# A change to a kernel

A Trainium2 kernel in raw Bass. Each change is traced through the code before it is run; then its result is given, and at the end why.

## The inputs

From the reference program:

~~~python
D_MODEL = 1024
BATCH = 1
SEQ = 512
DEPTH = 2
N_ATTN_HEADS = 4
QK_NOPE_DIM = 128
QK_ROPE_DIM = 64
QK_HEAD_DIM = QK_NOPE_DIM + QK_ROPE_DIM
V_HEAD_DIM = 128
Q_RANK = 256
KV_RANK = 128
ATTN_WIDTH = N_ATTN_HEADS * V_HEAD_DIM
ROPE_THETA = 10000.0
Q_BLOCK = 128
CONV_CH = 512
CONV_WIDTH = 31
CONV_PAD = CONV_WIDTH // 2
D_MIX = ATTN_WIDTH + CONV_CH
IN_WIDTH = Q_RANK + KV_RANK + QK_ROPE_DIM + 2 * CONV_CH
N_EXPERTS = 16
CAPACITY_FACTOR = 2
EXPERT_FF = 1024
N_MOD = 6
EPS = 1e-6
DEPTH_2 = 1
N_MEM = 256
CHUNK = 128
A_GROUPS = 8
A_WIDTH = 1024
A_GROUP_DIM = A_WIDTH // A_GROUPS
B_HEADS = 10
B_WIDTH = 1280
B_HEAD_DIM = B_WIDTH // B_HEADS
CONV_WIDTH_2 = 4
LRU_C = 8.0
C_HEADS = 4
C_HEAD_DIM = 256
C_WIDTH = C_HEADS * C_HEAD_DIM
N_BRANCH = 3
IN_WIDTH_2 = 2 * A_WIDTH + 2 * B_WIDTH + C_WIDTH + N_BRANCH * D_MODEL
SPLIT_POINTS = (A_WIDTH, 2 * A_WIDTH, 2 * A_WIDTH + B_WIDTH, 2 * A_WIDTH + 2 * B_WIDTH,
                2 * A_WIDTH + 2 * B_WIDTH + C_WIDTH)
def setup_inputs(seed=0):
    out = dict(first_inputs(seed))
    for name, value in second_inputs(seed + 1).items():
        if name != "x":
            out[name + "_2"] = value
    return out
def setup_inputs(seed=0):
    import zlib
    import numpy as np
    out = dict(_drawn_inputs(seed))
    spreads = {}
    factors = {'q_latent_g': 8.0,
     'kv_latent_g': 3.834,
     'q_head_g': 7.658,
     'k_head_g': 7.41,
     'conv_b': 5.205,
     'conv_norm_b': 8.0}
    for name, (base, spread) in spreads.items():
        noise = np.random.default_rng([zlib.crc32(name.encode()), seed]).standard_normal(out[name].shape)
        drawn = base * np.exp(spread * noise) if base else spread * noise
        out[name] = __import__('jax').numpy.asarray(drawn.astype(out[name].dtype))
    for name, factor in factors.items():
        out[name] = (out[name] * factor).astype(out[name].dtype)
    return out
~~~

## The kernel

This version passes the check below. Parts that the changes do not touch are left out, as marked.

~~~python
import math
from contextlib import ExitStack
import concourse.bass as bass
from concourse import mybir
F32 = mybir.dt.float32
I32 = mybir.dt.int32
ALU = mybir.AluOpType
ACT = mybir.ActivationFunctionType
AX_X = mybir.AxisListType.X
P = 128
D = 1024
KT = D // P
S = 512
TT = S // P
DEPTH = 2
N_MOD = 6
HEADS, NOPE, ROPE, VD = 4, 128, 64, 128
QK = NOPE + ROPE
Q_RANK, KV_RANK = 256, 128
CONV_CH, TAPS = 512, 31
CT = CONV_CH // P
PAD = TAPS // 2
YW = S + 2 * PAD
EXPERTS, CAP = 16, 64
PAIRS = EXPERTS // 2
# ... lines 26 to 28 left out
HALF = 512
# ... lines 30 to 35 left out
TWO_PI_C = 2 * PI - TWO_PI_A - TWO_PI_B
ROUND = 1.5 * 2.0 ** 23
# ... lines 38 to 43 stand in the diff
    def __init__(self, engine, semaphore):
        self.engine, self.semaphore, self.count = engine, semaphore, 0
# ... lines 46 to 48 left out
    def settle(self):
        self.engine.wait_ge(self.semaphore, self.count)
def input_columns():
    first = Q_RANK + KV_RANK + ROPE
    return [c0 + c * P for c in range(CT) for c0 in (first + CONV_CH, first)] + [0, P, Q_RANK, Q_RANK + KV_RANK]
def input_weights(region, i):
    if i < 2 * CT:
        at = (i + 8) % 12 * KT * P
        return region[:, at:at + KT * P].rearrange("p (k n) -> p k n", k=KT)
    first = Q_RANK + KV_RANK + ROPE
# ... lines 59 to 64 stand in the diff
    return region[:, 0:TT * D].rearrange("p (k n) -> p k n", k=KT)
def ada_landed(c, n):
# ... lines 67 to 70 left out
def load_rows(sp, A, M, n, ahead):
    rowsA, rowsB = vector_rows(M)
    def at(name):
        return A[name][bass.ds(n, 1)]
    row = 0
# ... lines 76 to 81 left out
    for r, name in ((QRG, "q_head_g"), (KRG, "k_head_g")):
        sp.dma_start(rowsA[r:r + 1, :].rearrange("p (a n) -> p a n", a=2),
                     at(name)[:, NOPE:QK].unsqueeze(1).to_broadcast([1, 2, ROPE])).then_inc(ahead["rows"], 16)
    sp.dma_start(rowsB[0:TAPS * CT, :], at("conv_w").rearrange("a t (c p) -> (a t c) p", p=P)).then_inc(ahead["rows"], 16)
def load_ada(sp, A, M, n, c, ahead):
    w_ada = A["w_ada"][bass.ds(n, 1)].rearrange("a (k p) n -> p (a k) n", p=P)
    sp.dma_start(ada_place(M, c), w_ada[:, :, HALF * c:HALF * (c + 1)]).then_inc(ahead["ada"][c], 16)
def load_input(sp, A, M, n, ahead):
# ... lines 90 to 97 stand in the diff
    c_rows, ones = M["one_hot_T"][:, 0:P], M["ones"]
    tables = M["ring"][:, TT * D + S:TT * D + 3 * S]
    cos, sin = tables[:, 0:S], tables[:, S:2 * S]
    pos_i = M["ring"][:, TT * D:TT * D + S].bitcast(I32)
# ... lines 102 to 104 left out
        sem(n) for n in ("x_turned", "c_turned", "x_kept", "c_act", "ones_set"))
    angle_ready, p_step, p_act = sem("angle_ready"), sem("p_step"), sem("p_act")
    with nc.Block() as block:
        @block.sync
        def _(sp):
            sp.dma_start(const[:], A["const"]).then_inc(const_in, 16)
            sp.dma_start(pos_i, A["positions"].to_broadcast([P, S])).then_inc(pos_in, 16)
            sp.dma_start(c_rows[0:KT, :], A["c"].rearrange("a (t p) -> (a t) p", p=P)).then_inc(c_in, 16)
            for t in range(TT):
                sp.dma_start(x_tok[:, t], A["x"][0, t * P:(t + 1) * P]).then_inc(x_in[t], 16)
# ... lines 115 to 121 stand in the diff
        def _(pe):
            pe.wait_ge(const_in, 16)
            pe.wait_ge(c_in, 16)
            pe.transpose(ps[:, 7, 0:KT], c_rows[0:KT, :], ident[0:KT, 0:KT]).then_inc(c_turned, 1)
# ... lines 126 to 172 left out
def layer(nc, A, sem, M, l, ahead):
    ps, const, xT, ring, scr = M["ps"], M["const"], M["xT"], M["ring"], M["scr"]
    ident, rot = const[:, C_IDENT:C_IDENT + P], const[:, C_ROT:C_ROT + P]
    eps = const[:, C_EPS6:C_EPS6 + 1]
    slot_row, slot_col = const[:, C_SLOT:C_SLOT + P], const[:, C_PSLOT:C_PSLOT + 1]
    ones = M["ones"]
    pair = const[:, C_PAIR:C_PAIR + 3 * GROUP // 2]
    cos, sin = ring[:, TABLES:TABLES + S], ring[:, TABLES + S:TABLES + 2 * S]
    hy, h_tok, one_hot_T = M["hy"], M["h_tok"], M["one_hot_T"]
# ... lines 182 to 185 left out
    vec, convw, mod, smod = (M[n] for n in ("vec", "convw", "mod", "smod"))
    CHUNK = TT * D
    ada = [ada_place(M, i) for i in ADA_PLACES]
# ... lines 189 to 194 left out
    first = Q_RANK + KV_RANK + ROPE
    in_cols = input_columns()
    IN_TILES = len(in_cols)
    w_in, w_in_low = ([input_weights(M[n], i) for i in range(IN_TILES)] for n in ("ring", "ring_r"))
# ... lines 199 to 206 left out
    chunk = [ring[:, i * CHUNK:(i + 1) * CHUNK].rearrange("p (k n) -> p k n", k=4) for i in range(6)]
# ... lines 208 to 217 left out
    sqs, acc, sig, krg = cut(one_hot_T, 0, 11), cut(one_hot_T, 11, 4), one_hot_T[:, 15 * HALF:16 * HALF], M["krg"]
# ... lines 219 to 224 left out
    root, head_rms, kd = M["krg"][:, 0:P], rin[:, 2, :], rin[:, 3, :]
# ... lines 226 to 236 left out
    rowsT_done, vec_ready, ada_in = sem("rowsT_done"), sem("vec_ready"), ahead["ada"]
# ... lines 238 to 241 left out
        sem(n) for n in ("w_in_split", "w_in_ready", "h_split", "h_low_ready", "prod_ready", "prod_used", "w_out_split", "w_out_ready", "mix_split", "mix_ready"))
# ... lines 243 to 246 left out
        sem(n) for n in ("qk_mm", "qk_ev", "rot_mm", "roped", "head_ss", "head_root", "head_cols", "kd_ready", "kb_mm", "qk_ready"))
    s_done, nm_ready, exp_done, prob_ready, t_done, pt_ev, pv_done, pv_ev = (
        sem(n) for n in ("s_done", "nm_ready", "exp_done", "prob_ready", "t_done", "pt_ev", "pv_done", "pv_ev"))
    conv_dve, cmean, cdev, csq, cvar, croot, cinv, cbc, cnorm, cmix = (
        sem(n) for n in ("conv_dve", "cmean", "cdev", "csq", "cvar", "croot", "cinv", "cbc", "cnorm", "cmix"))
    wout_done, x1_ready = sem("wout_done"), sem("x1_ready")
    r_mm, rT_kept, r_done, r_sub, r_exp, aff_ready, affT_done, htok_mm, htok_ev, rank_ready, rankT_done = (
        sem(n) for n in ("r_mm", "rT_kept", "r_done", "r_sub", "r_exp", "aff_ready", "affT_done", "htok_mm", "htok_ev", "rank_ready", "rankT_done"))
    chunk_in, early_in = [sem(f"chunk_in{i}") for i in range(6)], [sem(f"early_in{i}") for i in range(EARLY)]
    xe_kept, xeT_mm = sem("xe_kept"), sem("xeT_mm")
    chunk_used, s_built, xe_mm, xe_ready, st_mm, st_free, sg_ready, hid_ready, hidT_mm, hidT_ready, ye_free = (
        sem(n) for n in ("chunk_used", "s_built", "xe_mm", "xe_ready", "st_mm", "st_free", "sg_ready", "hid_ready", "hidT_mm", "hidT_ready", "ye_free"))
    ye_hi_ready, ye_lo_ready, out_done, x2_ready = (sem(n) for n in ("ye_hi_ready", "ye_lo_ready", "out_done", "x2_ready"))
# ... lines 260 to 267 left out
    def at(name):
        return A[name][bass.ds(l, 1)]
    with nc.Block() as block:
        @block.sync
        def _(sp):
            w_ada = at("w_ada").rearrange("a (k p) n -> p (a k) n", p=P)
            w = at("w_in").rearrange("a (k p) n -> p (a k) n", p=P)
            def ada_chunk(c):
# ... lines 276 to 281 stand in the diff
                    for i in (2 * piece, 2 * piece + 1):
                        sp.dma_start(w_in[i], w[:, :, in_cols[i]:in_cols[i] + P]).then_inc(w_in_in[piece], 16)
                else:
                    sp.wait_ge(ahead["tables"], 16)
                    sp.dma_start(ring[:, CHUNK:CHUNK + KT * first].rearrange("p (k n) -> p k n", k=KT), w[:, :, 0:first]).then_inc(w_in_in[piece], 16)
# ... lines 287 to 320 left out
            with sp.If(l < DEPTH - 1):
                after, used = (l + 1) % DEPTH, 6 * EXPERTS
                for c in range(3):
                    sp.wait_ge(chunk_used, used - (5 - c))
# ... lines 325 to 332 stand in the diff
            pool.memset(w_r[:, :, EXPERTS:GROUP], 0.0)
# ... lines 334 to 336 left out
            for c, taps in POOL_TAPS.items():
# ... lines 338 to 355 left out
        def _(pe):
            def grouped_sum(bank, col, x, start, stop):
                for g in range(TT):
                    mm = pe.matmul(ps[GROUP * g:GROUP * (g + 1), bank, col:col + P], ones[:, 0:GROUP], x[:, g * P:(g + 1) * P], start=start, stop=stop)
                return mm
            def broadcast(bank, x):
                for g in range(TT):
                    first = ident[:, GROUP * g:GROUP * g + 1].to_broadcast([P, P])
# ... lines 364 to 635 left out
            expert(EXPERTS - 2, False)
            pe.wait_ge(xe_ready, EXPERTS)
# ... lines 638 to 643 stand in the diff
                for kt in range(KT):
# ... lines 645 to 648 left out
                    act.activation(scr[:, kt % 4, :], xT[:, kt, :], ACT.Square).then_inc(n_sq, 1)
                act.wait_ge(n_ss, KT * (k + 1))
                act.activation(root, ps[:, 6 - 6 * k, 0:P], ACT.Sqrt, bias=eps, scale=1.0 / D).then_inc(n_root, 1)
            def modulate(k, shift):
                for kt in range(KT):
                    act.wait_ge(n_xn, KT * k + kt + 1)
                    act.activation(hT[:, kt, :], hT[:, kt, :], ACT.Identity, bias=mod[:, shift + kt:shift + kt + 1],
                                   scale=smod[:, KT * k + kt:KT * k + kt + 1]).then_inc(h_ready, 1)
# ... lines 657 to 662 stand in the diff
                if c >= 4:
                    act.wait_ge(ada_cols, c - 3)
                act.activation(ada_row[c % 4], ps[:, bank, 0:P], ACT.Copy).then_inc(ada_rows, 1)
            def w_in_split_tile(i):
                if i in (0, 2):
                    act.wait_ge(ahead["w_in"][i // 2], 32 * (l + 1))
# ... lines 669 to 677 left out
            def conv_products():
                n = 0
                for c, taps in POOL_TAPS.items():
                    for t in range(taps):
                        w, src = convw[:, t * CT + c:t * CT + c + 1], ypad[:, c, t:t + S]
# ... lines 683 to 723 left out
            for i in range(14):
                act.wait_ge(qk_mm, i + 1)
                src = ps[:, i % 6, :]
# ... lines 727 to 821 left out
        def _(dve):
# ... lines 823 to 1005 left out
            def pair_of_experts(n, first, last):
                for r in range(2):
# ... lines 1008 to 1010 left out
                    rows = slice(CAP * r, CAP * (r + 1))
# ... lines 1012 to 1025 left out
def memory(nc, ctx):
    M = dict(ps=ctx.enter_context(nc.psum_tensor("ps", [P, 8, 512], F32)))
    with nc.sbuf_tensor("xT_r", [P, KT, S], FR) as rounded:
        M["xT_r"] = rounded
    for name, shape in dict(xT=[P, KT, S], const=[P, C_ALL], ones=[P, P]).items():
        M[name] = ctx.enter_context(nc.sbuf_tensor(name, shape, F32))
    return M
def memory1(nc, ctx, M):
    M = dict(M)
    shared = dict(hy=[P, 2 * KT * S], h_tok=[P, TT * D], one_hot_T=[P, EXPERTS * S], ring=[P, 6 * TT * D])
    with ExitStack() as rounded:
        halves = dict(ring=[P, 3 * TT * D], ring2=[P, 3 * TT * D])
        for name, shape in {**shared, **halves}.items():
            M[name + "_r"] = rounded.enter_context(nc.sbuf_tensor(name + "_r", shape, FR))
    for name, shape in dict(
        **shared, scr=[P, 4, S],
        krg=[P, S], c_col=[P, KT], vec=[P, NVEC], convw=[P, TAPS * CT],
        mod=[P, N_MOD * KT], smod=[P, 2 * KT], stat=[P, 112],
        lg=[P, TT, EXPERTS], aff=[P, TT, EXPERTS], rankT=[P, TT, EXPERTS], top8=[EXPERTS, 8],
        sel_e=[EXPERTS, P], gcol=[P, 1],
    ).items():
        M[name] = ctx.enter_context(nc.sbuf_tensor(name, shape, F32))
# ... lines 1048 to 1050 left out
GROUPS_A = 8
B_W, B_HEADS, TAPS_B = 1280, 10, 4
C_HEADS, C_DIM = 4, 256
A_W, C_W = 1024, C_HEADS * C_DIM
# ... lines 1055 to 1057 left out
LRU_C = 8.0
Z_U, Z_V, Z_X, Z_G, Z_Q, Z_M = 0, A_W, 2 * A_W, 2 * A_W + B_W, 2 * A_W + 2 * B_W, 2 * A_W + 2 * B_W + C_W
SLOTS, SLOT = 4, KT * 2 * P
O_BANKS = (2, 3, 4, 5, 6, 7, 1, 0)
V_SLOTS, U_SLOTS = (1, 2, 3, 4), (5, 6, 7, 8)
GROUP_CHUNKS = 3 * PER_GROUP
AHEAD = 2
# ... lines 1065 to 1071 stand in the diff
    flat, u, v, ob, wT, vec, lru = (M[n] for n in ("tmp", "u", "v", "ob", "wT", "vec2", "lru"))
    tmp = flat[:, 0:10 * S].rearrange("p (k n) -> p k n", k=10)
    y, small = M["y"], M["small"]
    raw, w_low, w_high = ([M[name][:, i * SLOT:(i + 1) * SLOT] for i in range(SLOTS)] for name in ("raw", "raw_r", "w_high"))
    x_high, x_low = M["x_high"], M["xT_r"]
    act_high, u_low, ob_low, y_low, v_high = M["act_high"], M["u_r"], M["ob_r"], M["y_r"], M["v_r"]
    y_high = v_high[:].rearrange("p (k n) -> p k n", k=KT)
# ... lines 1079 to 1085 stand in the diff
    bv_row, lvg_row, lvb_row, bs_row = (row_in_y[:, i * D:(i + 1) * D] for i in range(4))
    w_s = ob[:, 0:GROUPS_A // 2, 2 * P:4 * P].rearrange("p a (b s) -> p a b s", b=2)
    spatial_out = [row_in_y[:, i * S:(i + 1) * S] for i in range(2)]
    padded = S + TAPS_B - 1
# ... lines 1090 to 1092 left out
    gate_sg = [tmp[:, 8 + i, :] for i in range(2)]
    mem_tok = flat[:, 0:MT * D].rearrange("p (t d) -> p t d", t=MT)
    memT = flat[:, 2048:2048 + KT * MEM].rearrange("p (k m) -> p k m", k=KT)
    kT = v[:, 0:KT * MEM].rearrange("p (k m) -> p k m", k=KT)
    vm = v[:, 2048:2048 + MT * C_W].rearrange("p (t d) -> p t d", t=MT)
# ... lines 1098 to 1106 stand in the diff
    l_inv, l_bc = sem("l_inv"), sem("l_bc")
    l_sum, l_dev, l_sq, l_ss, l_root, l_norm, l_ready = (sem(n) for n in ("l_sum", "l_dev", "l_sq", "l_ss", "l_root", "l_norm", "l_ready"))
    bz_mm, bz_ev, xc_ready, bg_mm, bg_ev, at_ready, m2_ready, mult_ready, ob_ready, lru_ready, pads_zero = (
        sem(n) for n in ("bz_mm", "bz_ev", "xc_ready", "bg_mm", "bg_ev", "at_ready", "m2_ready", "mult_ready", "ob_ready", "lru_ready", "pads_zero"))
    lru_exp = sem("lru_exp")
    ws_turned, ws_kept, wT_ready = sem("ws_turned"), sem("ws_kept"), sem("wT_ready")
    v_mm, v_biased, v_gelu, v_var, v_root, v_ready, u_mm, u_ready, sp_mm, oa_ready = (
        sem(n) for n in ("v_mm", "v_biased", "v_gelu", "v_var", "v_root", "v_ready", "u_mm", "u_ready", "sp_mm", "oa_ready"))
    mz_mm, m_mm, m_sg, m_y, zc_kept = sem("mz_mm"), sem("m_mm"), sem("m_sg"), sem("m_y"), sem("zc_kept")
    mem_var, mem_root, mem_norm, memT_mm, memT_ready, kv_mm, kv_ready, q_mm, q_ready = (
        sem(n) for n in ("mem_var", "mem_root", "mem_norm", "memT_mm", "memT_ready", "kv_mm", "kv_ready", "q_mm", "q_ready"))
    cs_done, cnm_ready, cexp_done, cdiag_ready, ct_done, cpt_ev, cpv_done, oc_ready = (
        sem(n) for n in ("cs_done", "cnm_ready", "cexp_done", "cdiag_ready", "ct_done", "cpt_ev", "cpv_done", "oc_ready"))
    ax_ready, wo_mm, wo_used = sem("ax_ready"), sem("wo_mm"), sem("wo_used")
    d2_step, a2_step = sem("d2_step"), sem("a2_step")
    def cols(name, c0, n=2 * P):
# ... lines 1123 to 1129 stand in the diff
        last_use.append((used, count))
    CH_H, CH_V, CH_U = {}, {}, {}
    for h in range(B_HEADS):
        CH_H[h] = len(chunks)
        chunk(two("w_in_2", Z_X, B_W, h * P), bz_mm, 2 * h + 2)
# ... lines 1135 to 1164 left out
    for n in range(4):
        chunk(cols("w_o_2", 2 * P * n), wo_mm, 2 * n + 2)
    CH_E = len(chunks)
    def slot_of(tensors, i):
# ... lines 1169 to 1193 stand in the diff
                else:
                    for a in range(2):
                        sp.dma_start(dst[:, :, a * P:(a + 1) * P], src[:, :, a, :]).then_inc(slot_in[i % SLOTS], 16)
        @block.gpsimd
        def _(pool):
            for i in range(2):
                zero = pool.memset(xpad[i][:, 0:TAPS_B - 1], 0.0)
            zero.then_inc(pads_zero, 1)
            for dst, src in ((bv_row, A["b_in_2"][:, Z_V:Z_V + A_W]), (lvg_row, A["ln_v_g_2"]), (lvb_row, A["ln_v_b_2"]),
                             (bs_row, A["b_s_2"].rearrange("a g t -> a (g t)"))):
                pool.dma_start(dst, src.to_broadcast([P, D])).then_inc(bc_in, 16)
# ... lines 1205 to 1215 stand in the diff
                for n, (s_high, s_low, m_high, m_low) in enumerate(terms):
# ... lines 1217 to 1230 left out
            def turn_vectors():
                pe.wait_ge(rows_in2, 16 * 15)
                pe.transpose(ps[:, 6, 0:NV1], rows1[0:NV1, :], ident[0:NV1, 0:NV1]).then_inc(rows_turned, 1)
                pe.transpose(ps[:, 7, 0:NV2 - NV1], rows2[0:NV2 - NV1, :], ident[0:NV2 - NV1, 0:NV2 - NV1]).then_inc(rows_turned, 1)
            def norm_sum(x, kt):
                return pe.matmul(ps[:, 0, :], ones[:], x[:, kt, :], start=(kt == 0), stop=(kt == KT - 1))
            def layer_norm(k, x):
                for kt in range(KT):
                    pe.wait_ge(l_sq, KT * k + kt + 1)
# ... lines 1240 to 1256 stand in the diff
                i = 2 * h + part
# ... lines 1258 to 1266 left out
            def v_tiles(n):
                pe.wait_ge(w_ready, CH_V[n] + 1)
                h, l = slot_of(w_high, CH_V[n]), slot_of(w_low, CH_V[n])
                for t in range(TT):
                    i, rows = TT * n + t, slice(t * P, (t + 1) * P)
# ... lines 1272 to 1355 left out
            for i in range(KT + 4 * MT):
# ... lines 1357 to 1364 left out
                else:
                    c, t = CH_K + 4 + (i - KT) // MT, (i - KT) % MT
                    pe.wait_ge(w_ready, c + 1)
                    h, l, rows = slot_of(w_high, c), slot_of(w_low, c), slice(t * P, (t + 1) * P)
# ... lines 1369 to 1420 left out
        def _(act):
            step = Steps(act, a2_step)
            for a in range(GROUPS_A // 2):
                act.dma_start(w_s[:, a], A["w_s_2"][0, 2 * a:2 * a + 2].rearrange("g t s -> t g s")).then_inc(ws_in, 16)
            act.dma_start(w_a, A["w_a_2"][0].rearrange("h i j -> i h j")).then_inc(wab_in, 16)
            act.dma_start(w_x, A["w_x_2"][0].rearrange("h i j -> i h j")).then_inc(wab_in, 16)
            def col(n):
                return vec[:, n:n + 1]
            split = [0]
            def ahead(i):
# ... lines 1431 to 1437 stand in the diff
                    act.wait_ge(l_dev, KT * k + kt + 1)
# ... lines 1439 to 1446 stand in the diff
                    ahead(1 - AHEAD)
                    act.wait_ge(vec2_ready, 2)
                for kt in range(KT):
                    act.wait_ge(l_norm, KT * k + kt + 1)
# ... lines 1451 to 1459 stand in the diff
                if k >= 1:
                    act.wait_ge(ob_ready, k)
                step(act.activation(rr, ps[:, 6, :], ACT.Sigmoid, bias=col(V_BA + k)))
                act.activation(ii, ps[:, 7, :], ACT.Sigmoid, bias=col(V_BX + k)).then_inc(bg_ev, 1)
                step.settle()
                act.wait_ge(lru_ready, 2)
                act.activation(aa, rr, ACT.Exp, scale=lru[:, 2, k:k + 1])
                act.activation(th, rr, ACT.Tanh, scale=lru[:, 3, k:k + 1]).then_inc(at_ready, 1)
# ... lines 1468 to 1470 left out
            def u_high(g):
                act.wait_ge(oa_ready, g + 1)
                act.activation(act_high[:, g, :], u[:, g, :], ACT.Copy).then_inc(u_split, 1)
            for h in range(B_HEADS):
# ... lines 1475 to 1477 left out
                if h >= 2:
# ... lines 1479 to 1484 stand in the diff
                if h >= 1:
                    head_root(h - 1)
                if h == V_SLOTS[-1] + 2:
                    act.wait_ge(v_var, TT)
                    act.activation(small[:, 16:20], small[:, 8:16].rearrange("p (t s) -> p t s", s=2)[:, :, 1], ACT.Sqrt, bias=eps).then_inc(v_root, 1)
# ... lines 1490 to 1598 left out
            for kt in range(KT):
# ... lines 1600 to 1602 left out
                act.activation(xT[:, kt, :], xT[:, kt, :], ACT.Identity, bias=col(V_BO + kt), scale=ALPHA).then_inc(ax_ready, 1)
        @block.vector
        def _(dve):
            step = Steps(dve, d2_step)
            def col(n):
                return vec[:, n:n + 1]
            def vectors():
                dve.wait_ge(rows_turned, 1)
# ... lines 1611 to 1627 stand in the diff
                for n in range(KT + 3):
# ... lines 1629 to 1631 left out
                    if kt < 0:
                        continue
# ... lines 1634 to 1667 stand in the diff
                if h >= 2:
                    dve.wait_ge(bg_mm, h - 1)
                x, src = xc[h % 2], xpad[h % 2]
                for t in range(TAPS_B):
                    w = col(V_CW + t * B_HEADS + h)
# ... lines 1673 to 1705 left out
            def positions(g):
# ... lines 1707 to 1709 left out
                step(dve.tensor_tensor(s.rearrange("p (c t) -> p c t", c=TT), ps[:, g % 2, :].rearrange("p (c t) -> p c t", c=TT),
                                       bs_row[:, g * P:(g + 1) * P].unsqueeze(1).to_broadcast([P, TT, P]), ALU.add))
                step.settle()
                dve.tensor_tensor(u[:, g, :], u[:, g, :], s, ALU.mult).then_inc(oa_ready, 1)
# ... lines 1714 to 1720 stand in the diff
                if last:
                    for g in (0, 1):
                        positions(g)
                if h >= 1:
# ... lines 1725 to 1730 stand in the diff
                    for g in (0, 1):
# ... lines 1732 to 1830 left out
            for kt in range(KT):
                dve.tensor_tensor(xT[:, kt, :], x_low[:, kt, :].bitcast(F32), x_high[:, kt, :].bitcast(F32), ALU.add).then_inc(x_whole, 1)
            for dt in range(KT):
                dve.wait_ge(ax_ready, dt + 1)
                dve.wait_ge(wo_mm, dt + 1)
                dve.tensor_tensor(xT[:, dt, :], ps[:, 2 + dt % 4, :], xT[:, dt, :], ALU.add).then_inc(wo_used, 1)
# ... lines 1837 to 1843 stand in the diff
def group_tile(n):
# ... lines 1845 to 1851 left out
    return out
# ... lines 1853 to 1859 stand in the diff
    raw, low, high = ([M[name][:, i * SLOT:(i + 1) * SLOT] for i in range(RING)] for name in ("ring3", "ring3_r", "ring3_high"))
# ... lines 1861 to 1865 left out
    at, V = 0, {}
# ... lines 1867 to 1885 left out
    l_dev, l_sq, l_ss, l_root, l_inv, l_bc, l_norm, l_ready = (sem(n) for n in ("r_dev", "r_sq", "r_ss", "r_root", "r_inv", "r_bc", "r_norm", "r_ready"))
    gl_mm, glT_kept, g_mm, g_sub, g_exp, e_sub, e_exp = (sem(n) for n in ("gl_mm", "glT_kept", "g_mm", "g_sub", "g_exp", "e_sub", "e_exp"))
    group_ready, count_mm, tg_ready, disp_ready, disp_mm, idx_ready, dest_ready = (
        sem(n) for n in ("group_ready", "count_mm", "tg_ready", "disp_ready", "disp_mm", "idx_ready", "dest_ready"))
    row_mm, row_kept, rows_out, hot0_ready = sem("row_mm"), sem("row_kept"), sem("rows_out"), sem("hot0_ready")
    slot_in = [sem(f"ring3_in{i}") for i in range(RING)]
    chunk_used, w_split, w_ready = sem("chunk_used3"), sem("w_split3"), sem("w_ready3")
# ... lines 1893 to 1895 left out
        sem(n) for n in ("sg_ready3", "hid_ready3", "hidT_mm3", "hidT_ready3", "hidT_low3", "y_kept"))
# ... lines 1897 to 1906 left out
    rows = A["rows"].rearrange("(t p) d -> t p d", p=P)
    with nc.Block() as block:
# ... lines 1909 to 2077 left out
                if n < UNITS and n % PER_GROUP == 2 and n // PER_GROUP + 1 < TILES:
                    turn_tokens(n // PER_GROUP + 1)
# ... lines 2080 to 2086 stand in the diff
                    act.wait_ge(l_ss, kt - 3)
                act.activation(tmp[:, kt % 4, :], xT[:, kt, :], ACT.Square).then_inc(l_sq, 1)
            act.wait_ge(l_ss, KT)
# ... lines 2090 to 2096 stand in the diff
                    act.activation(xtok[:, t, half * HALF:(half + 1) * HALF], ps[:, 4 + (2 * t + half) % 4, :], ACT.Copy).then_inc(row_kept, 1)
            act.wait_ge(gl_mm, 1)
            act.activation(V["lgT"], ps[:, 1, P:2 * P], ACT.Copy).then_inc(glT_kept, 1)
            keep_rows(0)
            act.wait_ge(g_sub, 1)
            act.activation(ex, ex, ACT.Exp).then_inc(g_exp, 1)
# ... lines 2103 to 2198 left out
                step(dve.tensor_scalar(hot[:, t, :], V["row"], pos[:, t:t + 1], None, ALU.is_equal))
# ... lines 2200 to 2279 left out
def memory3(nc, ctx, M):
    M = dict(M)
    shared = dict(ring3=[P, RING * SLOT])
    with ExitStack() as rounded:
        for name, shape in shared.items():
            M[name + "_r"] = rounded.enter_context(nc.sbuf_tensor(name + "_r", shape, FR))
    for name, shape in shared.items():
        M[name] = ctx.enter_context(nc.sbuf_tensor(name, shape, F32))
    for name, shape in dict(ring3_high=[P, RING * SLOT], xg_high=[P, 2, KT, P], xg_low=[P, 2, KT, P], hidT_high=[P, 2, 2, P], hidT_low=[P, 2, 2, P]).items():
        M[name] = ctx.enter_context(nc.sbuf_tensor(name, shape, FR))
    for name, shape in dict(xtok=[P, TT, D], route=[P, sum(ROUTE.values())], w_r2=[P, KT, GROUP], xg=[P, 2, D], yt=[P, 2, D], sg3=[P, 2, FF2],
                            hid3=[P, 2, FF2], hidT=[P, 2, 2, P], rows3=[P, 2 * D]).items():
        M[name] = ctx.enter_context(nc.sbuf_tensor(name, shape, F32))
    M["route_i"] = ctx.enter_context(nc.sbuf_tensor("route_i", [P, 3 * TILES], I32))
# ... lines 2294 to 2300 stand in the diff
    for name, shape in shared.items():
# ... lines 2302 to 2308 stand in the diff
    with ExitStack() as ctx:
        M = memory(nc, ctx)
        with ExitStack() as first:
            M1 = memory1(nc, first, M)
            ahead = prologue(nc, A, lambda name: ctx.enter_context(nc.semaphore(name)), M1)
            layer_sems = []
            def layer_sem(name):
                layer_sems.append(first.enter_context(nc.semaphore(name)))
                return layer_sems[-1]
            with nc.Fori(0, DEPTH) as l:
# ... lines 2319 to 2331 stand in the diff
                nc.gpsimd.sem_clear(range(n, next(m for m in range(n, 257) if m not in nums)))
            nc.all_engine_barrier()
        with ExitStack() as last:
            sparse(nc, A, lambda name: last.enter_context(nc.semaphore(name)), memory3(nc, last, M))
def constants():
# ... lines 2337 to 2341 left out
    for m in range(P):
        first = m % ROPE < half
# ... lines 2344 to 2351 left out
def kernel(**inputs):
# ... lines 2353 to 2357 left out
    arrays, A = {}, {}
    for name, value in [*inputs.items(), ("const", constants())]:
        a = _np.ascontiguousarray(value)
        arrays[f"in_{name}"] = a
        A[name] = nc.dram_tensor(f"in_{name}", a.shape, _mybir.dt.from_np(a.dtype), kind="ExternalInput").ap()
    A["rope"] = nc.dram_tensor("rope_tables", (P, 2 * S), F32, kind="Internal").ap()
    A["rows"] = nc.dram_tensor("token_rows", (S, D), F32, kind="Internal").ap()
    A["out"] = nc.dram_tensor("out_0", (1, S, D), F32, kind="ExternalOutput").ap()
    program(nc, A)
    return _run(nc, [arrays], core_ids=[0]).results[0]["out_0"]
~~~

## The check

Each version is built for the chip and then run in the instruction-level simulator with its race detector on. The run must end, and the outputs must be finite and agree with the reference within bounds. A version can fail by a data race, a semaphore race, a deadlock, NaN or inf, wrong values, a read of memory that it has not written, or a refusal by the build. The simulator fills memory that was never written with NaN and refuses most reads of bytes that still belong to an earlier tile. The race detector takes semaphore waits and drains, with what follows from them, as order. Queue order serves between TensorE's matmuls and transposes, except in the row-tile case below; on another engine it does not order a compute instruction's write after an earlier compute instruction's read, whatever the distance. It also counts as data races, when nothing orders them, two engines on one PSUM bank and 32-partition quadrant, reads included; two matmuls from different row tiles of one tiling mode into one bank and quadrant; and two Pool instructions in which different Q7 cores both read or both write the same 16 partitions, the cores being counted from each operand's start partition. A wait on an engine's compute instruction covers its earlier compute instructions. Most reads of SBUF or PSUM bytes last written under another tensor's name are refused, padding included.

## Change 1, to the kernel above

~~~diff
--- before.py
+++ after.py
@@ -38,6 +38,7 @@
 N1G, N2G, ADA, QLG, KVG, CB, CNG, CNB, QHG, KHG, QRG, KRG, NVEC = 0, 8, 16, 64, 66, 67, 71, 75, 79, 80, 81, 82, 83
 SHIFT1, SCALE1, GATE1, SHIFT2, SCALE2, GATE2 = (m * KT for m in range(N_MOD))
 C_IDENT, C_ROT, C_SLOT, C_PAIR, C_FREQ, C_PSLOT, C_EPS6, C_EPS5, C_ALL = 0, 128, 256, 384, 432, 433, 434, 435, 436
+C_L1G, C_L1B = C_ROT, C_ROT + KT
 GROUP = 32
 FR = mybir.dt.float32r
 class Steps:
@@ -59,6 +60,7 @@
     rest = region[:, TT * D:TT * D + KT * first].rearrange("p (k n) -> p k n", k=KT)
     c0 = input_columns()[i]
     return rest[:, :, c0:c0 + min(P, first - c0)]
+X_SUM = 4
 ADA_PLACES = (0, 1, 2, 3, 0, 1, 2, 0, 1, 2, 0, 1)
 def ada_place(M, i):
     region = M["h_tok"] if i == 3 else M["ring"][:, (3 + i) * TT * D:]
@@ -90,8 +92,36 @@
     w = A["w_in"][bass.ds(n, 1)].rearrange("a (k p) n -> p (a k) n", p=P)
     for i, c0 in enumerate(input_columns()[0:4]):
         sp.dma_start(input_weights(M["ring"], i), w[:, :, c0:c0 + P]).then_inc(ahead["w_in"][i // 2], 16)
+def two_columns(A, name, c0, step):
+    w = A[name][0].rearrange("(k p) n -> p k n", p=P)
+    return w[:, :, c0:c0 + 2 * step].rearrange("p k (a c) -> p k a c", a=2)
+def first_mixer_chunk(M, i):
+    return (M["h_tok"] if i < 2 else M["one_hot_T"])[:, (i % 2) * SLOT:(i % 2 + 1) * SLOT].rearrange("p (k n) -> p k n", k=KT)
+def load_mixer(sp, A, M, ahead):
+    h = 0
+    for i in range(SLOTS):
+        if i == 2:
+            src = A["w_in_2"][0].rearrange("(k p) n -> p k n", p=P)[:, :, Z_V:Z_V + 2 * P]
+            sp.dma_start(first_mixer_chunk(M, i), src).then_inc(ahead["slot_in"][i], 16)
+        else:
+            src = two_columns(A, "w_in_2", Z_X, B_W)[:, :, :, h * P:(h + 1) * P]
+            for a in range(2):
+                sp.dma_start(first_mixer_chunk(M, i)[:, :, a * P:(a + 1) * P], src[:, :, a, :]).then_inc(ahead["slot_in"][i], 16)
+            h += 1
+    rows1, rows2 = ahead["rows2"][:, 0:P], ahead["rows2"][:, P:2 * P]
+    row = 0
+    for name, n in (("b_in_2", 68), ("conv_b_2", 10), ("b_a_2", 10), ("b_x_2", 10), ("lam_2", 10)):
+        sp.dma_start(rows1[row:row + n, :], A[name].rearrange("a (k p) -> (a k) p", p=P)).then_inc(ahead["rows_in2"], 16)
+        row += n
+    sp.dma_start(rows2[0:40, :], A["conv_w_2"].rearrange("a t (c p) -> (a t c) p", p=P)).then_inc(ahead["rows_in2"], 16)
+    row = 40
+    for name in ("b_o_2", "ln_in_g_2", "ln_in_b_2", "ln_mem_g_2", "ln_mem_b_2", "ln1_g_2", "ln1_b_2", "ln2_g_2", "ln2_b_2"):
+        src = A[name] if len(A[name].shape) == 1 else A[name].rearrange("a d -> (a d)")
+        sp.dma_start(rows2[row:row + KT, :], src.rearrange("(k p) -> k p", p=P)).then_inc(ahead["rows_in2"], 16)
+        row += KT
 def prologue(nc, A, sem, M):
-    ahead = dict(tables=sem("tables_out"), rows=sem("ahead_rows"), ada=[sem(f"ada_in{i}") for i in range(4)], w_in=[sem(f"ahead_w_in{i}") for i in range(2)])
+    ahead = dict(tables=sem("tables_out"), rows=sem("ahead_rows"), ada=[sem(f"ada_in{i}") for i in range(4)], w_in=[sem(f"ahead_w_in{i}") for i in range(2)],
+                 slot_in=[sem(f"slot_in{i}") for i in range(SLOTS)], rows_in2=sem("rows_in2"), rows2=M["scr"][:, 3, 0:2 * P], chunk=[first_mixer_chunk(M, i) for i in range(SLOTS)])
     ps, const, xT = M["ps"], M["const"], M["xT"]
     ident = const[:, C_IDENT:C_IDENT + P]
     x_tok, scr = M["ring"][:, 0:TT * D].rearrange("p (t d) -> p t d", t=TT), M["scr"]
@@ -115,7 +145,6 @@
             load_rows(sp, A, M, 0, ahead)
             for c in range(4):
                 load_ada(sp, A, M, 0, c, ahead)
-            load_input(sp, A, M, 0, ahead)
             sp.wait_ge(p_act, 2)
             sp.dma_start(A["rope"], tables).then_inc(ahead["tables"], 16)
         @block.tensor
@@ -276,6 +305,7 @@
                 before = max(b for b in range(c) if ADA_PLACES[b] == ADA_PLACES[c])
                 sp.wait_ge(ada_used, before + 1)
                 sp.dma_start(ada[c], w_ada[:, :, HALF * c:HALF * (c + 1)]).then_inc(ada_in[ADA_PLACES[c]], 16)
+            load_input(sp, A, M, l, ahead)
             ada_chunk(4)
             for piece, then in ((2, (5, 6)), (3, (7,)), (CT, range(8, 12))):
                 if piece < CT:
@@ -325,8 +355,9 @@
                     load_ada(sp, A, M, after, c, ahead)
                 sp.wait_ge(xe_mm, EXPERTS)
                 load_ada(sp, A, M, after, 3, ahead)
-                sp.wait_ge(chunk_used, used)
-                load_input(sp, A, M, after, ahead)
+            with sp.If(l > DEPTH - 2):
+                sp.wait_ge(st_mm, EXPERTS)
+                load_mixer(sp, A, M, ahead)
         @block.gpsimd
         def _(pool):
             pool.wait_ge(ada_used, 4)
@@ -638,6 +669,9 @@
             scatter(PAIRS - 2)
             expert(EXPERTS - 1, True, PAIRS - 2)
             scatter(PAIRS - 1)
+            for dt in range(KT):
+                pe.wait_ge(x2_ready, KT * (PAIRS - 1) + (dt + 1))
+                grouped_sum(X_SUM, 0, xT[:, dt, :], dt == 0, dt == KT - 1)
         @block.scalar
         def _(act):
             def norm(k, shift):
@@ -657,6 +691,7 @@
                     if k == 0:
                         act.wait_ge(h_ready, kt + 1)
                         act.activation(h_high[:, kt, :], hT[:, kt, :], ACT.Copy).then_inc(h_split, 1)
+            act.activation(root[:, 0:1], eps, ACT.Sqrt)
             norm(0, SHIFT1)
             def ada_kept(c, bank):
                 act.wait_ge(ada_used, c + 1)
@@ -1065,7 +1100,7 @@
 LIFT = 2.0 ** 60
 V_BIN, V_CB, V_BA, V_BX, V_LAM, NV1 = 0, 68, 78, 88, 98, 108
 V_CW, V_BO, V_LIG, V_LIB, V_LMG, V_LMB, V_L1G, V_L1B, V_L2G, V_L2B, NV2 = (108 + n for n in (0, 40, 48, 56, 64, 72, 80, 88, 96, 104, 112))
-def second(nc, A, sem, M):
+def second(nc, A, sem, M, ahead_of):
     ps, const, xT, ones = M["ps"], M["const"], M["xT"], M["ones"]
     ident = const[:, C_IDENT:C_IDENT + P]
     eps = const[:, C_EPS5:C_EPS5 + 1]
@@ -1079,7 +1114,7 @@
     ob_high = [v_high[:, h * S:(h + 1) * S] for h in range(KT)] + [M["wT_r"][:].rearrange("p g t -> p (g t)")[:, h * S:(h + 1) * S] for h in range(B_HEADS - KT)]
     memT_high = act_high[:].rearrange("p k n -> p (k n)")[:, 0:KT * MEM].rearrange("p (k m) -> p k m", k=KT)
     memT_low = M["tmp_r"][:, 2048:2048 + KT * MEM].rearrange("p (k m) -> p k m", k=KT)
-    rows1, rows2 = u[:, 0, 0:P], u[:, 1, 0:P]
+    rows1, rows2 = ahead_of["rows2"][:, 0:P], ahead_of["rows2"][:, P:2 * P]
     v3 = v[:].rearrange("p (t d) -> p t d", t=TT)
     w_a, w_x = ob[:, :, 0:P], ob[:, :, P:2 * P]
     row_in_y = y[:].rearrange("p k n -> p (k n)")
@@ -1098,9 +1133,10 @@
     prob = flat[:, 0:768].rearrange("p (i m) -> p i m", i=3)
     PT = flat[:, 768:1792].rearrange("p (c n) -> p c n", c=MT)
     diag = flat[:, 2048:2432].rearrange("p (i n) -> p i n", i=3)
-    rows_in2, rows_turned, vec2_ready, bc_in, wab_in, ws_in, mem_in = (
-        sem(n) for n in ("rows_in2", "rows_turned", "vec2_ready", "bc_in", "wab_in", "ws_in", "mem_in"))
-    slot_in = [sem(f"slot_in{i}") for i in range(SLOTS)]
+    rows_in2, slot_in = ahead_of["rows_in2"], ahead_of["slot_in"]
+    rows_turned, vec2_ready, bc_in, wab_in, ws_in, mem_in = (
+        sem(n) for n in ("rows_turned", "vec2_ready", "bc_in", "wab_in", "ws_in", "mem_in"))
+    mean_kept, mean_bc = sem("mean_kept"), sem("mean_bc")
     w_split, w_ready, x_split, x_ready, u_split, u_low_ready, ob_split, ob_low_ready, y_split, y_low_ready, x_whole = (
         sem(n) for n in ("w_split", "w_ready", "x_split", "x_ready", "u_split", "u_low_ready", "ob_split", "ob_low_ready", "y_split", "y_low_ready", "x_whole"))
     memT_split, memT_low_ready = (sem(n) for n in ("memT_split", "memT_low_ready"))
@@ -1123,7 +1159,7 @@
         w = A[name][0].rearrange("(k p) n -> p k n", p=P)
         return w[:, :, c0:c0 + n]
     def two(name, c0, step, at):
-        return cols(name, c0, 2 * step).rearrange("p k (a c) -> p k a c", a=2)[:, :, :, at:at + P]
+        return two_columns(A, name, c0, step)[:, :, :, at:at + P]
     chunks, last_use = [], []
     def chunk(src, used, count):
         chunks.append(src)
@@ -1169,25 +1205,18 @@
         src = chunks[i]
         k, n = src.shape[1], math.prod(src.shape[2:])
         return tensors[i % SLOTS][:, 0:k * n].rearrange("p (k n) -> p k n", k=k)
+    def landed_chunk(i):
+        return ahead_of["chunk"][i] if i < SLOTS else slot_of(raw, i)
     sizes = [16 * (2 if len(src.shape) == 4 else 1) for src in chunks]
     def landed(i):
         return sum(sizes[i % SLOTS:i + 1:SLOTS])
     with nc.Block() as block:
         @block.sync
         def _(sp):
-            row = 0
-            for name, n in (("b_in_2", 68), ("conv_b_2", 10), ("b_a_2", 10), ("b_x_2", 10), ("lam_2", 10)):
-                sp.dma_start(rows1[row:row + n, :], A[name].rearrange("a (k p) -> (a k) p", p=P)).then_inc(rows_in2, 16)
-                row += n
-            sp.dma_start(rows2[0:40, :], A["conv_w_2"].rearrange("a t (c p) -> (a t c) p", p=P)).then_inc(rows_in2, 16)
-            row = 40
-            for name in ("b_o_2", "ln_in_g_2", "ln_in_b_2", "ln_mem_g_2", "ln_mem_b_2", "ln1_g_2", "ln1_b_2", "ln2_g_2", "ln2_b_2"):
-                src = A[name] if len(A[name].shape) == 1 else A[name].rearrange("a d -> (a d)")
-                sp.dma_start(rows2[row:row + KT, :], src.rearrange("(k p) -> k p", p=P)).then_inc(rows_in2, 16)
-                row += KT
             for i, src in enumerate(chunks):
-                if i >= SLOTS:
-                    sp.wait_ge(*last_use[i - SLOTS])
+                if i < SLOTS:
+                    continue
+                sp.wait_ge(*last_use[i - SLOTS])
                 dst = slot_of(raw, i)
                 if len(src.shape) == 3:
                     sp.dma_start(dst, src).then_inc(slot_in[i % SLOTS], 16)
@@ -1205,11 +1234,13 @@
             def low(i, dst, src, high):
                 pool.wait_ge(w_split, i + 1)
                 pool.tensor_tensor(dst, src, high.bitcast(F32), ALU.subtract).then_inc(w_ready, 1)
+            for i in range(AHEAD):
+                low(i, slot_of(w_low, i), landed_chunk(i), slot_of(w_high, i))
             pool.wait_ge(ws_kept, 2)
             pool.affine_select(out=wT[:], in_=wT[:], compare_op=ALU.is_ge, fill=0.0, base=0, pattern=[[0, GROUPS_A], [1, P]], channel_multiplier=-1).then_inc(wT_ready, 1)
             pool.wait_ge(w_ready, CH_MA)
             for i in range(CH_MA, CH_E):
-                low(i, slot_of(w_low, i), slot_of(raw, i), slot_of(w_high, i))
+                low(i, slot_of(w_low, i), landed_chunk(i), slot_of(w_high, i))
         @block.tensor
         def _(pe):
             def passes(out, terms, ready=None):
@@ -1240,17 +1271,18 @@
                     for g in range(TT):
                         mm = pe.matmul(ps[GROUP * g:GROUP * (g + 1), 1, 0:P], ones[:, 0:GROUP], tmp[:, kt % 4, g * P:(g + 1) * P], start=(kt == 0), stop=(kt == KT - 1))
                     mm.then_inc(l_ss, 1)
-                if k == 0:
-                    turn_vectors()
                 pe.wait_ge(l_inv, k + 1)
                 pe.wait_ge(l_dev, KT * (k + 1))
                 for g in range(TT):
                     first = ident[:, GROUP * g:GROUP * g + 1].to_broadcast([P, P])
                     mm = pe.matmul(ps[:, 0, g * P:(g + 1) * P], first, tmp[:, 4, 0:P], start=True, stop=True)
                 mm.then_inc(l_bc, 1)
-            for kt in range(KT):
-                mm = norm_sum(xT, kt)
-            mm.then_inc(l_sum, 1)
+            pe.wait_ge(mean_kept, 1)
+            for g in range(TT):
+                first = ident[:, GROUP * g:GROUP * g + 1].to_broadcast([P, P])
+                mm = pe.matmul(ps[:, 0, g * P:(g + 1) * P], first, tmp[:, 5, 0:P], start=True, stop=True)
+            mm.then_inc(mean_bc, 1)
+            turn_vectors()
             layer_norm(0, xT)
             pe.wait_ge(vec2_ready, 2)
             def head_tile(h, part):
@@ -1431,7 +1463,7 @@
                 while split[0] <= min(i + AHEAD, CH_E - 1):
                     n = split[0]
                     act.wait_ge(slot_in[n % SLOTS], landed(n))
-                    act.activation(slot_of(w_high, n), slot_of(raw, n), ACT.Copy).then_inc(w_split, 1)
+                    act.activation(slot_of(w_high, n), landed_chunk(n), ACT.Copy).then_inc(w_split, 1)
                     split[0] += 1
             def layer_norm(k, x, gain, bias, last=None):
                 for kt in range(KT):
@@ -1439,8 +1471,6 @@
                     if kt >= 4:
                         act.wait_ge(l_ss, KT * k + kt - 3)
                     act.activation(tmp[:, kt % 4, :], x[:, kt, :], ACT.Square).then_inc(l_sq, 1)
-                if k == 0:
-                    ahead(-AHEAD)
                 act.wait_ge(l_ss, KT * (k + 1))
                 act.activation(tmp[:, 4, 0:P], ps[:, 1, 0:P], ACT.Sqrt, bias=eps, scale=1.0 / D).then_inc(l_root, 1)
                 if k == 0:
@@ -1451,9 +1481,9 @@
                     act.activation(x[:, kt, :], x[:, kt, :], ACT.Identity, bias=col(bias + kt), scale=col(gain + kt)).then_inc(l_ready, 1)
                     act.wait_ge(l_ready, KT * k + kt + 1)
                     act.activation(x_high[:, kt, :], x[:, kt, :], ACT.Copy).then_inc(x_split, 1)
+            act.activation(tmp[:, 4, 0:1], eps, ACT.Sqrt)
+            ahead(-AHEAD)
             layer_norm(0, xT, V_LIG, V_LIB)
-            act.wait_ge(lru_ready, 1)
-            act.activation(lru[:, 1, :], lru[:, 0, :], ACT.Exp, scale=-1.0).then_inc(lru_exp, 1)
             act.wait_ge(pads_zero, 1)
             def head_factors(k):
                 act.wait_ge(bg_mm, k + 1)
@@ -1479,6 +1509,9 @@
                     act.wait_ge(xc_ready, h - 1)
                 act.activation(xpad[h % 2][:, TAPS_B - 1:], ps[:, 2 + (2 * h) % 4, :], ACT.Identity, bias=col(V_BIN + Z_X // P + h)).then_inc(bz_ev, 1)
                 ahead(CH_H[h])
+                if h == 0:
+                    act.wait_ge(lru_ready, 1)
+                    act.activation(lru[:, 1, :], lru[:, 0, :], ACT.Exp, scale=-1.0).then_inc(lru_exp, 1)
                 if h == B_HEADS - 1:
                     for g in (0, 1):
                         u_high(g)
@@ -1611,17 +1644,18 @@
                 dve.tensor_copy(vec[:, 0:NV1], ps[:, 6, 0:NV1]).then_inc(vec2_ready, 1)
                 dve.wait_ge(rows_turned, 2)
                 dve.tensor_copy(vec[:, NV1:NV2], ps[:, 7, 0:NV2 - NV1]).then_inc(vec2_ready, 1)
+                dve.tensor_copy(const[:, C_L1G:C_L1G + 2 * KT], ps[:, 7, V_L1G - NV1:V_L1G - NV1 + 2 * KT]).then_inc(vec2_ready, 1)
                 dve.wait_ge(vec2_ready, 2)
                 lam = vec[:, V_LAM:V_LAM + B_HEADS]
                 step(dve.tensor_scalar(lru[:, 4, :], lam, -1.0, None, ALU.mult))
                 step.settle()
                 dve.tensor_tensor(lru[:, 0, :], lam, lru[:, 4, :], ALU.max).then_inc(lru_ready, 1)
             def layer_norm(k, x):
-                dve.wait_ge(l_sum, k + 1)
+                dve.tensor_scalar(tmp[:, 5, 0:P], ps[:, X_SUM, 0:P], 1.0 / D, None, ALU.mult).then_inc(mean_kept, 1)
+                dve.wait_ge(mean_bc, 1)
                 for kt in range(KT):
-                    dve.scalar_tensor_tensor(x[:, kt, :], ps[:, 0, :], -1.0 / D, x[:, kt, :], ALU.mult, ALU.add).then_inc(l_dev, 1)
-                if k == 0:
-                    vectors()
+                    dve.tensor_tensor(x[:, kt, :], x[:, kt, :], ps[:, 0, :], ALU.subtract).then_inc(l_dev, 1)
+                vectors()
                 dve.wait_ge(l_root, k + 1)
                 dve.reciprocal(tmp[:, 4, 0:P], tmp[:, 4, 0:P]).then_inc(l_inv, 1)
                 dve.wait_ge(l_bc, k + 1)
@@ -1634,34 +1668,35 @@
                     dve.wait_ge(x_split, KT * k + kt + 1)
                     dve.tensor_tensor(x_low[:, kt, :], x[:, kt, :], x_high[:, kt, :].bitcast(F32), ALU.subtract).then_inc(x_ready, 1)
             layer_norm(0, xT)
-            e, s, s2, acc = lru[:, 1, :], lru[:, 2, :], lru[:, 3, :], lru[:, 5, :]
-            dve.wait_ge(lru_exp, 1)
-            step(dve.tensor_scalar(s, e, 2.0, None, ALU.add))
-            step.settle()
-            step(dve.reciprocal(s, s))
-            step.settle()
-            step(dve.tensor_tensor(s, s, e, ALU.mult))
-            step.settle()
-            step(dve.tensor_tensor(s2, s, s, ALU.mult))
-            step(dve.memset(acc, 2.0 / 19))
-            for n in range(17, 0, -2):
+            def decay():
+                e, s, s2, acc = lru[:, 1, :], lru[:, 2, :], lru[:, 3, :], lru[:, 5, :]
+                dve.wait_ge(lru_exp, 1)
+                step(dve.tensor_scalar(s, e, 2.0, None, ALU.add))
                 step.settle()
-                step(dve.tensor_tensor(acc, acc, s2, ALU.mult))
+                step(dve.reciprocal(s, s))
                 step.settle()
-                step(dve.tensor_scalar(acc, acc, 2.0 / n, None, ALU.add))
-            step.settle()
-            step(dve.tensor_tensor(acc, acc, s, ALU.mult))
-            step.settle()
-            step(dve.scalar_tensor_tensor(acc, lru[:, 4, :], 0.0, acc, ALU.max, ALU.add))
-            step.settle()
-            step(dve.tensor_scalar(s, acc, -LRU_C, None, ALU.mult))
-            dve.tensor_scalar(s2, acc, LRU_C, None, ALU.mult).then_inc(lru_ready, 1)
-            next_low = [0]
+                step(dve.tensor_tensor(s, s, e, ALU.mult))
+                step.settle()
+                step(dve.tensor_tensor(s2, s, s, ALU.mult))
+                step(dve.memset(acc, 2.0 / 19))
+                for n in range(17, 0, -2):
+                    step.settle()
+                    step(dve.tensor_tensor(acc, acc, s2, ALU.mult))
+                    step.settle()
+                    step(dve.tensor_scalar(acc, acc, 2.0 / n, None, ALU.add))
+                step.settle()
+                step(dve.tensor_tensor(acc, acc, s, ALU.mult))
+                step.settle()
+                step(dve.scalar_tensor_tensor(acc, lru[:, 4, :], 0.0, acc, ALU.max, ALU.add))
+                step.settle()
+                step(dve.tensor_scalar(s, acc, -LRU_C, None, ALU.mult))
+                dve.tensor_scalar(s2, acc, LRU_C, None, ALU.mult).then_inc(lru_ready, 1)
+            next_low = [AHEAD]
             def low(i):
                 while next_low[0] <= min(i + AHEAD, CH_MA - 1):
                     n = next_low[0]
                     dve.wait_ge(w_split, n + 1)
-                    dve.tensor_tensor(slot_of(w_low, n), slot_of(raw, n), slot_of(w_high, n).bitcast(F32), ALU.subtract).then_inc(w_ready, 1)
+                    dve.tensor_tensor(slot_of(w_low, n), landed_chunk(n), slot_of(w_high, n).bitcast(F32), ALU.subtract).then_inc(w_ready, 1)
                     next_low[0] += 1
             def head_conv(h):
                 dve.wait_ge(bz_ev, 2 * h + 1)
@@ -1714,7 +1749,7 @@
             def u_rest(k):
                 dve.wait_ge(u_split, k + 1)
                 dve.tensor_tensor(u_low[:, k, :], u[:, k, :], act_high[:, k, :].bitcast(F32), ALU.subtract).then_inc(u_low_ready, 1)
-            low(1 - AHEAD)
+            dve.wait_ge(w_ready, AHEAD)
             dve.wait_ge(bc_in, 64)
             for h in range(B_HEADS):
                 last = h == B_HEADS - 1
@@ -1725,6 +1760,8 @@
                     head_square(h - 1)
                 head_conv(h)
                 low(CH_H[h])
+                if h == 0:
+                    decay()
                 if last:
                     for g in (2, 3):
                         positions(g)
@@ -1837,7 +1874,7 @@
 TILES = TT + EXP_GROUPS - 1
 UNITS = TILES * PER_GROUP
 RING = 7
-PLAIN = (0, 1, 2)
+PLAIN = (0, 1, 2, 3)
 ROUTE = dict(bg=20, lgT=P, gl=TT * 20, ex=16, gpad=28, a=64, b=16, c=16, d=16, top=4, rest=4, ptop=4, prio=4, thr=4, i128=6, irow=7,
              ng=4, cmp=16, tiles=4, tend=4, cmp7=21, tgf=7, toff=4, sl=16, slot=4, ge=24, tidx=4, pos=4, oht=28, vals=24, mov=168,
              dsp=42, df=7, row=P, upper=P, hot=TT * P, hot0=TT * P, stats=12, mv=2, rstd=1)
@@ -1853,7 +1890,7 @@
 def is_split(kind, n):
     return kind != "down" or n % PER_GROUP not in PLAIN
 def sparse(nc, A, sem, M):
-    ps, const, xT, ones, vec = M["ps"], M["const"], M["xT"], M["ones"], M["vec2"]
+    ps, const, xT, ones = M["ps"], M["const"], M["xT"], M["ones"]
     ident = const[:, C_IDENT:C_IDENT + P]
     eps = const[:, C_EPS5:C_EPS5 + 1]
     tmp, xtok, small, w_g = M["ring3"][:, 0:5 * S].rearrange("p (k n) -> p k n", k=5), M["xtok"], M["route"], M["w_r2"]
@@ -2080,7 +2117,7 @@
         @block.scalar
         def _(act):
             def col(n):
-                return vec[:, n:n + 1]
+                return const[:, n:n + 1]
             for kt in range(KT):
                 act.wait_ge(l_dev, kt + 1)
                 if kt >= 4:
@@ -2090,7 +2127,7 @@
             act.activation(tmp[:, 4, 0:P], ps[:, 1, 0:P], ACT.Sqrt, bias=eps, scale=1.0 / D).then_inc(l_root, 1)
             for kt in range(KT):
                 act.wait_ge(l_norm, kt + 1)
-                act.activation(xT[:, kt, :], xT[:, kt, :], ACT.Identity, bias=col(V_L1B + kt), scale=col(V_L1G + kt)).then_inc(l_ready, 1)
+                act.activation(xT[:, kt, :], xT[:, kt, :], ACT.Identity, bias=col(C_L1B + kt), scale=col(C_L1G + kt)).then_inc(l_ready, 1)
             def keep_rows(t):
                 for half in range(2):
                     act.wait_ge(row_mm, 2 * t + half + 1)
@@ -2294,7 +2331,7 @@
     return M
 def memory2(nc, ctx, M):
     M = dict(M)
-    shared = dict(wT=[P, GROUPS_A, P], raw=[P, SLOTS * SLOT], u=[P, KT, S], ob=[P, B_HEADS, S], y=[P, KT, S], v=[P, TT * D], tmp=[P, 8 * S + 2 * (S + TAPS_B - 1)])
+    shared = dict(u=[P, KT, S], y=[P, KT, S], raw=[P, SLOTS * SLOT], wT=[P, GROUPS_A, P], ob=[P, B_HEADS, S], v=[P, TT * D], tmp=[P, 8 * S + 2 * (S + TAPS_B - 1)])
     with ExitStack() as rounded:
         for name, shape in shared.items():
             M[name + "_r"] = rounded.enter_context(nc.sbuf_tensor(name + "_r", shape, FR))
@@ -2302,7 +2339,7 @@
         M[name] = ctx.enter_context(nc.sbuf_tensor(name, shape, F32))
     for name, shape in dict(w_high=[P, SLOTS * SLOT], x_high=[P, KT, S], act_high=[P, KT, S]).items():
         M[name] = ctx.enter_context(nc.sbuf_tensor(name, shape, FR))
-    for name, shape in dict(lru=[P, 6, B_HEADS], small=[P, 112]).items():
+    for name, shape in dict(lru=[P, 6, B_HEADS], small=[P, 112], vec2=[P, NV2]).items():
         M[name] = ctx.enter_context(nc.sbuf_tensor(name, shape, F32))
     return M
 def program(nc, A):
@@ -2319,13 +2356,12 @@
                 layer(nc, A, layer_sem, M1, l, ahead)
                 nc.gpsimd.sem_clear(range(layer_sems[0].num, layer_sems[-1].num + 1))
                 nc.all_engine_barrier()
-        M["vec2"] = ctx.enter_context(nc.sbuf_tensor("vec2", [P, NV2], F32))
         second_sems = []
         with ExitStack() as mixer:
             def second_sem(name):
                 second_sems.append(mixer.enter_context(nc.semaphore(name)))
                 return second_sems[-1]
-            second(nc, A, second_sem, memory2(nc, mixer, M))
+            second(nc, A, second_sem, memory2(nc, mixer, M), ahead)
             nums = sorted(x.num for x in second_sems)
             starts = [n for n in nums if n - 1 not in nums]
             for n in starts:
~~~

### Trace

1. The diff, in order.
- Constants: `C_L1G, C_L1B` alias columns 128..143 of `const`; `X_SUM = 4` names a PSUM bank.
- `load_mixer`: DMAs to `h_tok`, `one_hot_T` and `scr[:, 3, 0:256]`; `slot_in` and `rows_in2` move to the outer scope.
- `load_input`: moves from the prologue and from the layer tail to the layer start.
- Layer tail: SP gets a second `If` that waits on `st_mm`; PE adds `grouped_sum` into bank 4.
- ACT: one-column Sqrt into `root` (layer) and into `tmp[:, 4, 0:1]` (second).
- Second: rows and the first four chunks come from the old tensors; Pool makes the first two low parts; the mean comes from bank 4 through `tmp[:, 5, 0:P]` and bank 0; `turn_vectors` moves; a third copy goes to `const`; `decay()` moves to h = 0.
- Sparse: `PLAIN` grows and gains come from `const`. `memory2` is reordered and takes `vec2`.

2. Constants. V_L1G = 188 and NV1 = 108, so the third copy reads `ps[:, 7, 80:96]`: eight gain columns, then eight bias columns. They land at C_ROT..C_ROT+15, and `C_L1B = C_ROT + KT` agrees. The rotation matrix is read only in `layer`, which ends before `all_engine_barrier`. `const` outlives `memory2`, so sparse reads it under the same name.

3. Can PE write bank 7 while the third copy reads it? PE's `vec2_ready, 2` passes after the second copy. Before that, `pe.wait_ge(l_inv, k + 1)` stands in `layer_norm(0, xT)`, and `l_inv` is incremented by DVE after `vectors()`. A wait covers DVE's earlier instructions, so the copy is done. All increments of `vec2_ready` come from DVE, so counting is unambiguous.

4. Addresses, in bytes after `ones`. Memory1: hy 0..32768, h_tok 32768..49152, one_hot_T 49152..81920, ring 81920..180224, scr 180224..188416. One slot is 2048 words, 8192 bytes. Chunks 0..3 occupy 32768..65536.
Memory2: u 0..16384, y ..32768, raw 32768..65536, wT ..69632, ob ..90112, v ..106496, tmp ..127000, w_high 127008..159776, x_high ..176160, act_high ..192544.
`raw` lies exactly over the landed chunks, slot for slot. The low part goes to `raw_r`, the same bytes as its source, element for element, as `raw` did before.

5. Is anything written over the landed data before its read? Pool's row DMAs go to `y`, and ACT's go to `ob` from 69632: both outside. The rows at scr slab 3 are 186368..187392, inside `act_high`. ACT's `u_high` comes after `oa_ready`, and ACT has passed `vec2_ready, 2`, which follows `rows_turned`. PE's reads are over by then, and the bytes still carry the name `scr`.

6. Space: 192544 + 240 + 448 + 880 = 194112, plus xT 16384, const 1744 and ones 512, is 212752, a little more with alignment. The SBUF budget is about 208 KiB. The same tensors stood together before, so moving `vec2` adds nothing; memory3 loses 880 bytes.

7. Chunk order: `load_mixer` places h0, h1, V, h2. `V_SLOTS` begins at 1, consistent with V third, though the chunk-building lines are left out. Increments are 32, 32, 16, 32, and `sizes` gives 32 for four-dimensional sources and 16 for the other. Chunk 4 is the first DMA into `raw` and waits `last_use[0]` = (`bz_mm`, 2). Row DMAs number 5 + 1 + 9 = 15, matching `16 * 15`. Row counts are 108 and 40 + 72 = 112.

8. `w_ready`: could Pool and DVE increments be confused? Pool does 0 and 1, and needs `w_split` 1 and 2 from `ahead(-AHEAD)` and `ahead(1 - AHEAD)`. DVE waits `w_ready` ≥ 2 before its first increment, with `next_low` at 2. Pool resumes only at `w_ready` ≥ CH_MA. The phases never overlap. Pool does these two before `ws_kept`, so that wait does not hold them up.

9. Mean. Each `grouped_sum` puts tokens 128g..128g+127 on partitions 32g..32g+31 of bank 4. Each quadrant has its own `start` at dt = 0 and runs to dt = 7. The Trainium skill's PSUM page clears has_written by bank and quadrant, and says different column tiles may share a bank. DVE scales by 1/D, and PE selects row 32g with the identity column into bank 0 columns. `x - mean` then has one PSUM input, which is legal. Column slab 5 of `tmp` is apart from slabs 0..4 used by the norm. Later PE writes of bank 4 follow `mean_kept`; bank 0's next write waits `l_dev, 8`. All four steps form a chain with no cycle.

10. Is the sum final and ordered? `x2_ready` is awaited at 57 for dt = 0, 60 for dt = 3 and 64 for dt = 7, the end of KT · PAIRS = 64. DVE's read in `second` comes after the barrier. Whether bank 4 is still read by DVE for a later dt while PE starts dt = 0 depends on the scatter's banks; those lines are left out.

11. `load_mixer` destinations during the last layer. It waits `st_mm` ≥ 16. That the last reads of `h_tok`, `one_hot_T` columns 0..4095 and `scr` slab 3 precede that matmul cannot be shown: the expert and scatter bodies are left out. No printed tail line reads these ranges.

12. `load_input`: i = 0..3 gives ring words 8192..12287. The ada places in the ring are at words 12288 onward, and the prologue's x, position and table buffers end at 5632. Each layer now issues four DMAs, two per semaphore, 32 each: `32 * (l + 1)` agrees for l = 0 and 1. The removed `chunk_used` wait guarded a load made inside the same block; now the barrier stands between.

13. New Sqrt columns. Does a later full write of `root` race with it? ACT's later write waits `n_ss`, which PE reaches after ACT's squares, later than the preload; that orders it. `tmp[:, 4]` is ordered likewise through `l_ss`. Each input `eps` comes from `const`, loaded in the prologue.

14. Decay. ACT at h = 0 gives `bz_ev`, splits up to chunk 2, then waits `lru_ready, 1`, already given in `vectors()`. DVE does `head_conv(0)`, `low(0)` with `w_split` ≥ 3, then waits `lru_exp`. ACT needs `lru_ready, 2` only in `head_factors`, which also waits `bg_mm`. DVE's dependent steps keep their `settle` calls. No cycle appears.

15. `PLAIN = (0, 1, 2, 3)`: `is_split` feeds the counts; the remaining users are left out. Plain fp32 would not reduce accuracy. Sparse's printed lines need no `vec` any more. Semaphores: the layer scope gains five and second loses a net three; `sem_clear` in second works from the actual numbers.

16. Weighing: no printed line yields a fault. The riskiest accesses are the DMAs into old tensors read across `memory2`; the equality `raw` = 32768..65536 and the barrier close their reading side. The unprinted bank use of the scatter and the late use of `scr` slab 3 leave residual risk of a data race. The forecast is a pass.

Verdict before the run: it passes the check (chance of passing: 73 in 100).

### Result

The version passed the check. It also gave the right result on a Trainium2 chip.

## Why change 1 passed

A near version read memory that it had not written, or went out of bounds:

~~~text
RuntimeError: Attempt to read data for sbuf tensor raw (id: 42) accessed memory that's potentially conflicting with
  - h_tok (line 1082, 
~~~

From that version to this one:

~~~diff
--- before.py
+++ after.py
@@ -1236,5 +1236,5 @@
                 pool.tensor_tensor(dst, src, high.bitcast(F32), ALU.subtract).then_inc(w_ready, 1)
             for i in range(AHEAD):
-                low(i, slot_of(w_low, i), slot_of(raw, i), slot_of(w_high, i))
+                low(i, slot_of(w_low, i), landed_chunk(i), slot_of(w_high, i))
             pool.wait_ge(ws_kept, 2)
             pool.affine_select(out=wT[:], in_=wT[:], compare_op=ALU.is_ge, fill=0.0, base=0, pattern=[[0, GROUPS_A], [1, P]], channel_multiplier=-1).then_inc(wT_ready, 1)
~~~

The easiest place to break was the hand-over of the first four weight chunks. `load_mixer` writes them through `first_mixer_chunk`, chunks 0 and 1 in `h_tok`, 2 and 3 in `one_hot_T`, while `raw` later occupies the same bytes, 32768 to 65536 after `ones`. Equal addresses are not enough: the stated check refuses most reads of bytes last written under another tensor's name.

The printed readers obey this. ACT's split, Pool's `low(i, slot_of(w_low, i), landed_chunk(i), slot_of(w_high, i))` and DVE's `low` all go through `landed_chunk`, which returns `ahead_of["chunk"][i]` for `i < SLOTS`. From chunk 4 on, SP has written under the name `raw` and `slot_of(raw, i)` is right.

The near version differs only in Pool's line, which read `slot_of(raw, i)` for i = 0 and 1. Its message names a read of `raw` conflicting with `h_tok`, exactly where those two chunks lie.

Order holds too. `slot_in` gates the split, and Pool waits `w_split`. Chunk 4 waits for `bz_mm`. The body of PE's `head_tile` is left out, but if it waits for `w_ready` as the printed `v_tiles` does, the slot is not overwritten before its low part is made.

The trace in hindsight. Steps 4, 7 and 8 carry the pass: address match, increments 32, 32, 16, 32, and the `w_ready` phases recount correctly.

Step 16 is false in "the equality `raw` = 32768..65536 and the barrier close their reading side". The near version had both and was refused; the name used by `landed_chunk` closes it. Step 5 applied the name rule only to the `scr` rows.

Step 15 is false in "the layer scope gains five": the five semaphores come from `prologue` through `ctx`, and the layer's own list gains none.

Steps 10 and 11 rested on left-out scatter and expert lines, and step 15 on unseen users of `PLAIN`. The run reports no race or wrong value there. It names no ordering lines.

To carry over. When data loaded under one tensor's name is handed to a later tensor at the same address, check every reader on every engine for the name it uses until the new tensor has been written; matching bytes and a barrier do not satisfy this checker.
